# A change to a kernel

A Trainium2 kernel in raw Bass. Each change is traced through the code before it is run; then its result is given, and at the end why.

## The inputs

From the reference program:

~~~python
D_MODEL = 1024
BATCH = 1
SEQ = 512
DEPTH = 2
GRID_W = 64
CTX_LEN = 256
HEAD_DIM = 64
D_CONV = 512
CONV_K = 31
NA_HEADS = 8
NA_MAX_ROWS = 8
NA_COLS = 16
WA_HEADS = 8
WA_KV_HEADS = 2
WA_WINDOW = 128
WA_BLOCK = 128
ROPE_BASE = 10000.0
EPS = 1e-6
D_NA = NA_HEADS * HEAD_DIM
D_WA = WA_HEADS * HEAD_DIM
D_WA_KV = WA_KV_HEADS * HEAD_DIM
SPLIT_SIZES = (2 * D_CONV, D_CONV, D_NA, D_NA, D_NA, D_NA, D_WA, D_WA_KV, D_WA_KV, D_WA, 3 * D_MODEL)
D_IN = sum(SPLIT_SIZES)
SPLIT_POINTS = tuple(int(v) for v in np.cumsum(SPLIT_SIZES)[:-1])
SPLIT_STARTS = (0,) + SPLIT_POINTS
N_MIXERS = 2
LRU_WIDTH = 1280
LRU_BLOCKS = 10
LRU_BLOCK_W = LRU_WIDTH // LRU_BLOCKS
LRU_CONV = 4
LRU_C = 8.0
N_HEADS = 16
N_KV = 4
GROUP = N_HEADS // N_KV
N_BRANCH = 3
CMP_BLOCK = 32
CMP_STRIDE = 16
CMP_HIDDEN = 256
SEL_BLOCK = 64
N_SELECT = 8
WINDOW = 512
Q_BLOCK = 64
FORCED_BONUS = 1e4
NEG = -1e30
Q_COLS = N_HEADS * HEAD_DIM
KV_COLS = 2 * N_KV * HEAD_DIM
D_FF = 3072
FFN_CONV = 3
def setup_inputs(seed=0):
    out = dict(first_inputs(seed))
    for name, value in second_inputs(seed + 1).items():
        if name != "x":
            out[name + "_2"] = value
    return out
def setup_inputs(seed=0):
    import zlib
    import numpy as np
    out = dict(_drawn_inputs(seed))
    spreads = {}
    factors = {'norm_g': 8.0,
     'b_ada': 3.615,
     'conv_b': 8.0,
     'cln_g': 8.0,
     'cln_b': 8.0,
     'na_q_norm': 8.0,
     'na_k_norm': 8.0,
     'na_rpb': 8.0,
     'wa_q_norm': 8.0,
     'wa_k_norm': 8.0,
     'wa_sink': 8.0,
     'lru_gate_b_2': 180.096,
     'nsa_cmp_b1_2': 64.0,
     'ffn_conv_b_2': 30.648,
     'lru_norm_g_2': 64.0,
     'lru_conv_b_2': 64.0,
     'lru_gate_w_2': 47.424,
     'lru_a_param_2': 62.04,
     'nsa_norm_g_2': 8.0,
     'nsa_w_in_2': 3.337,
     'nsa_cmp_pos_2': 8.0,
     'nsa_cmp_w1_2': 5.437,
     'nsa_cmp_w2_2': 4.496,
     'nsa_w_out_2': 3.132,
     'ffn_norm_g_2': 8.0,
     'lru_w_in_2': 8.0,
     'lru_conv_w_2': 8.0,
     'lru_w_out_2': 8.0}
    for name, (base, spread) in spreads.items():
        noise = np.random.default_rng([zlib.crc32(name.encode()), seed]).standard_normal(out[name].shape)
        drawn = base * np.exp(spread * noise) if base else spread * noise
        out[name] = jnp.asarray(drawn.astype(out[name].dtype))
    for name, factor in factors.items():
        out[name] = (out[name] * factor).astype(out[name].dtype)
    return out
~~~

## The kernel

This version passes the check below. Parts that the changes do not touch are left out, as marked.

~~~python
import math
from contextlib import ExitStack
import numpy as np
import concourse.bass as bass
from concourse import mybir
F32 = mybir.dt.float32
F32R = mybir.dt.float32r
ALU = mybir.AluOpType
ACT = mybir.ActivationFunctionType
AX = mybir.AxisListType
S = 512
NCTX = 256
NT = S + NCTX
# ... lines 14 to 17 left out
NSPL = 3
# ... lines 19 to 33 left out
SM_N = _n
# ... lines 35 to 48 left out
        self.count, self.latest, self.at, self.seen = {}, {}, {}, {}
# ... lines 50 to 56 left out
    def did(self, name, *keys, by=1):
        n = self.count[name] = self.count.get(name, 0) + by
        self.latest[name.split("_")[0]] = (name, n)
        for k in keys:
            self.at.setdefault(k, []).append((name, n))
        return self.sem(name), by
# ... lines 63 to 65 left out
    def due(self, who, *keys):
        need, seen = {}, self.seen.setdefault(who, {})
        for k in listed(keys):
            for name, n in (self.known[k] if self.known is not None else ()):
                if n > seen.get(name, 0):
                    need[name] = seen[name] = n
        return [(self.sem(name), n) for name, n in sorted(need.items())]
# ... lines 73 to 76 left out
        self.slot, self.after = {}, {}
    def take(self, name):
        i = self.idle.pop(0)
        self.slot[name], self.after[name] = i, self.free[i]
    def release(self, name, *keys):
        i = self.slot[name]
        assert i not in self.idle
        self.idle.append(i)
        self.free[i] = list(keys)
    def of(self, name):
        return self.slots[self.slot[name]]
    def lend(self, which):
        assert all(i in self.idle for i in which)
# ... lines 90 to 97 left out
        self.banks, self.free, self.held, self.after = banks, free, {}, {}
    def take(self, name, which):
        self.held[name] = which
        self.after[name] = listed([self.free[i] for i in which])
        for i in which:
            self.free[i] = None
# ... lines 104 to 106 left out
    def of(self, name):
        return self.banks[self.held[name][0]]
class Inert:
    def then_inc(self, sem, by): return self
    def wait_ge(self, sem, n): return self
    def matmul(self, *a, **k): return self
    def transpose(self, *a, **k): return self
    def activation(self, *a, **k): return self
# ... lines 115 to 117 left out
    def tensor_scalar(self, *a, **k): return self
    def scalar_tensor_tensor(self, *a, **k): return self
    def tensor_tensor_scan(self, *a, **k): return self
    def tensor_reduce(self, *a, **k): return self
    def tensor_tensor_reduce(self, *a, **k): return self
    def reciprocal(self, *a, **k): return self
    def memset(self, *a, **k): return self
# ... lines 125 to 134 left out
NTK, RX = (NT, S), (R768, R512)
# ... lines 136 to 141 left out
def window(br, t):
    if t >= 4:
# ... lines 144 to 152 stand in the diff
        self.pairs, self.stat = Ring(PS), Ring(STAT)
        self.tmp = self.T_ring = Ring(T)
        self.W, self.wj, self.parts = [], {}, {}
        self.steps, self.sub = {}, {}
        self.orders, self.banks, self.pts = {}, {}, {}
        self.ticks = 0
        self.begin()
        for L in range(2):
# ... lines 161 to 199 left out
    def mod_end(self, L, c):
        self.tmp.take(("row", L, c))
        self.pairs.release(("mod", L, c), ("row", L, c))
        self.pairs.take(("modt", L, c))
        self.tmp.release(("row", L, c), ("modt", L, c))
        self.pairs.release(("modt", L, c), ("modv", L, c))
    def tick(self, n):
        for _ in range(n):
            if self.ticks < 32:
                c, k = divmod(self.ticks, 8)
# ... lines 210 to 217 stand in the diff
            self.pairs.take(("x", i))
# ... lines 219 to 252 left out
    def branch(self, L, br):
        cq, ck, cv, cg = (3584, 4096, 4224, 4352) if br else (1536, 2048, 2560, 3072)
        cm = 4864 + 1024 * (1 + br)
        nt, nst = (6 if L == 0 else 4), len(score_parts(L, br))
        def lin(kind, m, col):
            return [("lin", (kind, L, br, m), k, f"w_in{L}", (col + 128 * m) // 128, 8) for k in range(8)]
        def chain(kind, m):
# ... lines 260 to 267 left out
            if br:
                c[14] = [("rot", nm)]
# ... lines 270 to 299 stand in the diff
                out.append(u)
                if u[0] == "lin" and not br:
                    n += 1
                    if n % every == 0 and taps:
                        out.append(taps.pop())
            return out
        taps = [("taps", L)] * (TAPS[L][0] - 2 * (3 - L) * TAPS[L][1])
        order, late = [], {}
        for ph in range(5):
# ... lines 309 to 319 stand in the diff
            for kind, m, col in chunks:
                for k, v in chain(kind, m).items():
                    at.setdefault(len(steps) + k, []).extend(v)
# ... lines 323 to 326 left out
            if ph and not br:
                at.setdefault(2, []).append(("vt", ("av", L, br, ph - 1)))
                at.setdefault(3, []).append(("vout", ("av", L, br, ph - 1)))
            if ph < 4:
# ... lines 331 to 371 stand in the diff
            assert i in self.pairs.idle
        lent = self.pairs.lend([2, 3])
        p2, p3 = lent.slots
        B = self.banks[L, br] = Banks([p2[:, 0:512], p2[:, 512:1024], p3[:, 0:512], p3[:, 512:1024]],
                                      [lent.free[0], lent.free[0], lent.free[1], lent.free[1]])
        pt = self.pts[L, br] = Ring([0, 1])
        turn, tmp, pairs = 0, self.tmp, self.pairs
        for u in order:
# ... lines 380 to 416 left out
            elif kind == "paev":
                pairs.release(nm, ("yc",) + nm[1:])
                tmp.release((("cm",) + nm[1:], "g"), ("y", L, 1, nm[3]))
            elif kind == "cgev":
# ... lines 421 to 426 stand in the diff
                pairs.take(("mean", L))
# ... lines 428 to 434 left out
                self.rsqrt(("ln", L), ("var", L))
# ... lines 436 to 447 stand in the diff
                turn += 1
                pt.take(u)
                B.release(u, ("ex",) + u[1:])
# ... lines 451 to 457 stand in the diff
            elif kind == "gate":
# ... lines 459 to 485 left out
        nm = ("rx", m)
# ... lines 487 to 601 left out
        steps = [dict(id=("ns", qt, h), qt=qt, nw=128 * qt + 128, nh=nh, h=h)
                 for qt, nh in ((0, 2), (1, 2), (2, 1), (3, 1)) for h in range(0, 16, nh)]
        sring, lent = self.pairs.lend([0, 1, 2]), self.pairs.lend([3])
        p3 = lent.slots[0]
# ... lines 606 to 631 left out
def build(nc, t, out):
    ctx = ExitStack()
    def sb(name, shape, dt=F32, stack=ctx):
        return stack.enter_context(nc.sbuf_tensor(name, shape, dt))
    with ctx:
        X = sb("X", [128, 8, S])
        RAW = [sb(f"RAW{i}", [128, 1024]) for i in range(NRAW)]
        WH = [sb(f"WH{i}", [128, 1024], F32R) for i in range(NSPL)]
        WL = [sb(f"WL{i}", [128, 1024], F32R) for i in range(NSPL)]
        CO = sb("CO", [128, 512])
# ... lines 642 to 644 left out
        STAT = sb("STAT", [128, 8, 8])
        PS = ctx.enter_context(nc.psum_tensor("PS", [128, 4, 1024], F32))
# ... lines 647 to 658 left out
        OO, QA, QB, KA, KB, VV, QG, PT, AGH, AGL = ({} for _ in range(10))
        MKR, IDR, RC, ER, BS, BT = ([None, None] for _ in range(6))
        for L in range(2):
# ... lines 662 to 747 left out
        did, due, here = E.did, E.due, E.here
        P = Plan([PS[:, i, :] for i in range(4)], [STAT[:, i, :] for i in range(8)], T, U)
# ... lines 750 to 752 left out
        def sm(name, a=0, n=None):
            o, w = SM_AT[name]
            return smc(o + a, o + a + (w - a if n is None else n))
# ... lines 756 to 762 left out
        done = {"act": 0, "dve": 0, "pool": 0, "sync": 0}
# ... lines 764 to 923 left out
        def pe_mod_end(pe, L, c):
            row, ps = buf(("row", L, c)), pairs.of(("modt", L, c))
            for w in due("pe", ("row", L, c), pairs.after["modt", L, c], ("co",)):
                pe.wait_ge(*w)
            for m in range(6):
                mm = pe.transpose(ps[:, 4 * m:4 * m + 4], row[0:4, 128 * m:128 * m + 128], ident[0:4, 0:4])
            mm.then_inc(*did("pe_modt", ("modt", L, c)))
        def act_mod_end(act, L, c):
            for w in due("act", ("mm", L, c, 7), was(("row", L, c))):
                act.wait_ge(*w)
            act.activation(buf(("row", L, c))[0:4, 0:NT], pairs.of(("mod", L, c))[0:4, 0:NT], ACT.Copy).then_inc(*did("act_row", ("row", L, c)))
        def dve_mod_end(dve, L, c):
            p3 = pairs.of(("modt", L, c))[:, 0:24].rearrange("p (m q) -> p m q", m=6)
            dst = MODS[L][:, 6 * c:6 * c + 6, :]
            for w in due("dve", ("modt", L, c), ("sm",)):
                dve.wait_ge(*w)
            dve.tensor_tensor(dst, p3[:, :, 0:2], sm(f"b_ada{L}", 6 * c, 6).unsqueeze(2).broadcast_to([128, 6, 2]), ALU.add).then_inc(*did("dve_mod", ("modb", L, c)))
            for w in due("dve", ("modb", L, c)):
                dve.wait_ge(*w)
            dve.tensor_tensor(dst, dst, p3[:, :, 2:4], ALU.add).then_inc(*did("dve_mod", ("modv", L, c), ("mods", L)))
# ... lines 944 to 981 left out
        def dve_softplus(dve):
# ... lines 983 to 1014 left out
            dve.tensor_tensor(C8[:, 5, :], C8[:, 5, :], C8[:, 4, :], ALU.add).then_inc(*did("dve_c8", ("c8c",)))
# ... lines 1016 to 1018 left out
        def ticks():
            return iter([(c, k) for c in range(4) for k in range(8)])
        def pe_tick(pe, it, n):
            for c, k in [x for x in (next(it, None) for _ in range(n)) if x]:
# ... lines 1023 to 1025 left out
                for q, wt in enumerate((WH[j % NSPL], WL[j % NSPL])):
# ... lines 1027 to 1044 stand in the diff
            return lambda k: (HH[L][:, k, :], HL[L][:, k, :])
# ... lines 1046 to 1145 left out
        NM = STAT[:, :, :].rearrange("p a b -> p (a b)")
# ... lines 1147 to 1158 left out
        def ranges_of(L, kind):
            return R768 if kind in ("ak", "av") else RX[L]
        def tokens(L, kind):
# ... lines 1162 to 1169 stand in the diff
            return [("sc", L, br, p, 1, len(score_parts(L, br)) - 1)] + ([("sk", L, br, p, 1)] if br else [])
# ... lines 1171 to 1174 left out
        def pe_step(pe, L, u):
            nm, k, n = u[1], u[2], u[5]
            ps, j = pairs.of(nm), P.wj[nm, 0]
            hi, lo = WH[j % NSPL], WL[j % NSPL]
# ... lines 1179 to 1192 left out
        def pe_attn(pe, L, br):
            here("pe", ("attn", L, br))
            B, it = P.banks[L, br], ticks()
            for u in P.orders[L, br]:
# ... lines 1197 to 1212 left out
                elif u[0] in ("ln1", "lnv"):
# ... lines 1214 to 1219 stand in the diff
            nm = u[1]
            if u[0] == "nrm2":
# ... lines 1222 to 1226 left out
                mm.then_inc(*did("pe_nrm", (nm, "sum")))
            else:
                for w in due("pe", (nm, "y"), pairs.after[nm, "p3"]):
                    pe.wait_ge(*w)
                pe.matmul(pairs.of((nm, "p3"))[:, 0:S], rmat, buf((nm, "q"))[:, 0:S], start=True, stop=True).then_inc(*did("pe_nrm", (nm, "rot")))
        def pe_values(pe, nm):
# ... lines 1233 to 1235 left out
            for i in range(6):
# ... lines 1237 to 1259 stand in the diff
            mm.then_inc(*did("pe_row", ("rowt",) + u[1:]))
        def pe_scores(pe, L, br, u, B):
# ... lines 1262 to 1266 left out
            for key, q0, n, c in parts:
# ... lines 1268 to 1273 left out
                tiles = range(q0 // 128, (q0 + n) // 128) if br and key < S else ()
# ... lines 1275 to 1280 left out
            mm.then_inc(*did("pe_sc", ("sc",) + u[1:]))
# ... lines 1282 to 1288 stand in the diff
                for w in due("pe", ("ex",) + u[1:], (("av", L, br, 0 if br else p), "out"), ("vone", L, br), B.after["o", L, br, p, f] if k == 0 else None):
# ... lines 1290 to 1292 left out
                first = i == 0 if ctx_q else k == 0
                end = (i == 1 if ctx_q else k == last and i == len(parts[k]) - 1) and not br
                mm = pe.matmul(dst, VV[L, br][:, b, 64 * g:64 * g + 128], src, start=first, stop=end)
            mm.then_inc(*did("pe_pv", ("pv",) + u[1:]))
        def pe_sink(pe, L, br, u):
            p, f = u[3:]
            at = 64 + 32 * f
            pick = CO[at:at + 1, 192:320] if slot(br, p, f) else CO[at:at + 1, 256:384]
# ... lines 1301 to 1307 stand in the diff
                act.wait_ge(*w)
            act.activation(KB[L, br][64:65, :, :].rearrange("p s (a n) -> p (s a) n", n=128), ones[64:65, :].unsqueeze(1).broadcast_to([1, 12, 128]), ACT.Copy).then_inc(*did("act_mk", ("kone", L, br)))
            if br:
# ... lines 1311 to 1313 left out
                act.activation(MKR[L][:, :], PT[L, 1][0][:, 0:256], ACT.Copy).then_inc(*did("act_mk", ("masks", L)))
        def act_attn(act, L, br):
# ... lines 1316 to 1322 stand in the diff
                if u[0] == "lin":
# ... lines 1324 to 1329 left out
                elif u[0] in ("ln1", "ln2", "ln3", "ln4"):
# ... lines 1331 to 1336 stand in the diff
                    act.activation(CSG[L][:, nm[3], :], pairs.of(nm)[:, 0:ntk], ACT.Silu).then_inc(*did("act_gate", ("cgs", L, nm[3])))
# ... lines 1338 to 1349 left out
                elif u[0] in ("gev", "mgev"):
# ... lines 1351 to 1353 left out
                    if nm not in tail:
# ... lines 1355 to 1360 stand in the diff
                    p, f, k = u[3:]
                    n = sum(x[2] for x in score_parts(L, br)[k])
                    biased = not br and 2 <= k < 4
                    R = P.pts[L, br]
                    for w in due("act", ("ba" if biased else "sc",) + u[1:], R.after[u], ("masks", L) if br else ("attn", L, br)):
                        act.wait_ge(*w)
                    act.activation(PT[L, br][R.of(u)][:, 0:n], B.of(u)[:, 0:n], ACT.Exp).then_inc(*did("act_ex", ("ex",) + u[1:]))
                elif u[0] == "split":
# ... lines 1369 to 1371 left out
                    for dst, src in gated(L, br, AGH[L, br][:, m, :], OO[L, br][:, m, :]):
                        for w in due("act", ("gated", L, br, m, 0), ("gated", L, br, m, 1), ("attnout", L, br)):
                            act.wait_ge(*w)
                        act.activation(dst, src, ACT.Copy).then_inc(*did("act_g", (nm, "hi")))
# ... lines 1376 to 1397 left out
        def act_out(act, L, br, nm):
# ... lines 1399 to 1401 left out
            A, B_ = (KA[L, br], KA[L, br]) if kind == "ak" else (QA[L, br], QB[L, br])
            to = [(A[0:64, 0, 0:n], 0, "h0"), (A[0:64, 1, 0:n], 64, "h1"), (B_[64:128, 0, 0:n], 0, "d0") if kind == "ak" else (B_[0:64, 1, 0:n], 64, "d1")]
            for dst, at, key in to:
                for w in due("act", done_, scores_read(L, br, p - 1), ("attn", L, br)):
                    act.wait_ge(*w)
                act.activation(dst, y[at:at + 64, 0:n], ACT.Copy).then_inc(*did("act_st", (nm, key), (nm, "out")))
        def act_rows(act, L, br, u, B):
            p, f, half = u[3:]
            a0, n = (512, 256) if half else (0, 512)
            row = QB[L, br][64:65, f, a0:a0 + n]
# ... lines 1412 to 1425 stand in the diff
            last = ("sk", L, br, p, f) if br else ("pv", L, br, p, f, len(score_parts(L, br)) - 1)
            for w in due("act", last, ("attn", L, br)):
# ... lines 1428 to 1431 left out
            act.activation(r, r, ACT.Exp, scale=-1.0).then_inc(*did("act_fin", ("r0",) + u[1:]))
        def dve_attn(dve, L, br, tg):
# ... lines 1434 to 1437 left out
            for u in P.orders[L, br]:
# ... lines 1439 to 1447 left out
                elif u[0] == "set":
# ... lines 1449 to 1461 stand in the diff
                    dve_rotate(dve, L, nm)
                elif u[0] == "out":
                    dve_out(dve, L, br, nm)
                elif u[0] == "vout":
# ... lines 1466 to 1468 left out
                    dve.tensor_copy(dst, pairs.of((nm, "t"))[:, 0:NT].rearrange("p (b g d) -> p b g d", b=6, g=2)).then_inc(*did("dve_vt", (nm, "out")))
                elif u[0] == "max":
                    dve_max(dve, L, br, u, B)
                elif u[0] == "st":
                    if not br and 2 <= u[5] < 4:
# ... lines 1474 to 1476 left out
                        dve.tensor_tensor(ps, ps, BT[L][:, c:c + 512], ALU.add).then_inc(*did("dve_ba", ("ba",) + u[1:]))
                elif u[0] == "fin":
                    dve_fin(dve, L, br, u)
                elif u[0] == "split":
# ... lines 1481 to 1483 left out
                    for (dst, src), (hi, _) in zip(gated(L, br, AGL[L, br][:, m, :], OO[L, br][:, m, :]), gated(L, br, AGH[L, br][:, m, :].bitcast(F32), OO[L, br][:, m, :])):
                        for w in due("dve", (nm, "hi"), ("gated", L, br, m, 0), ("gated", L, br, m, 1), ("attnout", L, br)):
                            dve.wait_ge(*w)
# ... lines 1487 to 1493 stand in the diff
                    m, by, key = nm[3], ("cm" if u[0] == "paev" else "mg",) + nm[1:], "yc" if u[0] == "paev" else "yp"
# ... lines 1495 to 1500 left out
                    dve.tensor_tensor(Y[L][:, m, :], Y[L][:, m, :], sg, ALU.add).then_inc(*did("dve_y", ("y", L, 1 + br, m)))
# ... lines 1502 to 1527 left out
        def dve_rotate(dve, L, nm):
# ... lines 1529 to 1535 left out
            dve.tensor_tensor(q0[:, 0:S], q0[:, 0:S], b[:, 0:S], ALU.add).then_inc(*did("dve_q", (nm, "y2")))
        def dve_out(dve, L, br, nm):
            kind, p, n = nm[0], nm[3], tokens(L, nm[0])
            y = buf((nm, "q"))
            if kind == "ak":
                A, B_ = KA[L, br], KB[L, br]
                to = [(B_[0:64, 0, 0:n], 0, A[0:64, 0, 0:n], "h0"), (B_[0:64, 1, 0:n], 64, A[64:128, 1, 0:n], "p1")]
            else:
                A, B_ = QA[L, br], QB[L, br]
                to = [(A[64:128, 0, 0:n], 0, A[0:64, 0, 0:n], "h0"), (A[64:128, 1, 0:n], 64, B_[64:128, 1, 0:n], "p1")]
            for dst, at, hi, key in to:
                for w in due("dve", (nm, key), scores_read(L, br, p - 1), ("attn", L, br)):
# ... lines 1548 to 1570 stand in the diff
            den, r = sums(L, br, u)
            for w in due("dve", ("r0",) + u[1:]):
                dve.wait_ge(*w)
            dve.tensor_tensor(den, den, r, ALU.mult).then_inc(*did("dve_fin", ("r1",) + u[1:]))
            for w in due("dve", ("r1",) + u[1:]):
                dve.wait_ge(*w)
# ... lines 1577 to 1583 stand in the diff
            for w in due("pool", ("attn", L, br)):
                pool.wait_ge(*w)
# ... lines 1586 to 1592 stand in the diff
                    kind, p, n = nm[0], nm[3], tokens(L, nm[0])
                    y = buf((nm, "q"))
                    to = [(KA[L, br][64:128, 1, 0:n], 64, "p1")] if kind == "ak" else [(QB[L, br][64:128, 1, 0:n], 64, "p1"), (QB[L, br][0:64, 0, 0:n], 0, "p0")]
                    for dst, at, key in to:
                        for w in due("pool", (nm, "y2") if br else (nm, "y"), scores_read(L, br, p - 1), ("pool", L, br, turn)):
                            pool.wait_ge(*w)
                        turn += 1
# ... lines 1600 to 1608 stand in the diff
                    p, f = u[3:]
                    sg = buf((("ag", L, br, p), "g"))[64 * f:64 * f + 64, :]
                    o = OO[L, br][64 * f:64 * f + 64, p, :]
                    both_ = [(by_col(o[:, 0:S]), natural(sg[:, 0:S]))] + ([(o[:, S:ntk], sg[:, S:ntk])] if ntk > S else []) if not br else [(o[:, 0:ntk], sg[:, 0:ntk])]
                    for dst, src in both_:
                        for w in due("pool", ("fin",) + u[1:], (("ag", L, br, p), "g"), ("pool", L, br, turn)):
# ... lines 1615 to 1625 stand in the diff
            sp_loads(sp, P.wj[("ak", L, 1, 0), 0] + 2)
            for w in due("sync", ("attn", L, 1)):
                sp.wait_ge(*w)
            sp.dma_start(RC[L][:, :], t["rope"][:, :]).then_inc(*did("q_rc", ("rope", L), by=16))
            sp.dma_start(PT[L, 1][0][:, 0:256], t["wmask"][:, :]).then_inc(*did("q_mk", ("wmask", L), by=16))
        def sp_lru(sp):
# ... lines 1632 to 1634 left out
            sp.dma_start(SM[:, :], t["sm"][:, SM_1:]).then_inc(*did("q_sm2", ("sm2",), by=16))
# ... lines 1636 to 2324 left out
                            dve.scalar_tensor_tensor(OT[qt][:, c:c + 64], ps[:, o:o + 64], sv[:, k:k + 1], OT[qt][:, c:c + 64], ALU.mult, ALU.add).then_inc(*did("dve_fin", ("fin", s["id"]), *([] if b else [("fo", s["id"], j)])))
# ... lines 2326 to 2429 left out
        done.update(act=0, dve=0, pool=0, sync=0)
# ... lines 2431 to 2479 left out
    keys = (np.arange(512) - 64) % 512
# ... lines 2481 to 2507 left out
    sm = np.zeros((128, SM_N), np.float32)
# ... lines 2509 to 2554 left out
~~~

## The check

Each version is built for the chip and then run in the instruction-level simulator with its race detector on. The run must end, and the outputs must be finite and agree with the reference within bounds. A version can fail by a data race, a semaphore race, a deadlock, NaN or inf, wrong values, a read of memory that it has not written, or a refusal by the build. The simulator fills memory that was never written with NaN and refuses most reads of bytes that still belong to an earlier tile.

## Change 1, to the kernel above

~~~diff
--- before.py
+++ after.py
@@ -144,9 +144,12 @@
         return []
     if br:
         lo, hi = max(t - 1, 0), min(t + 2, 4)
-        return [(128 * lo, 128 * (hi - lo), 512)]
+        return [(128 * lo, 128 * (hi - lo), 128)]
     return [(384, 128, 0), (0, 128, 128)] if t == 3 else [(128 * t, 256, 0)]
 TAPS = ((124, 6), (62, 3))
+HOLDS = ((2, 2, 3), (3, 3, 3))
+def maxima(L, br):
+    return [(0,), (1,), (2,), (3,)] + ([(-1,)] if br else []) + ([(4, 5)] if L == 0 else [])
 SLOPES = [float(np.float32(2.0 ** (-8.0 * (h + 1) / 16))) for h in range(16)]
 class Plan:
     def __init__(self, PS, STAT, T, U):
@@ -210,8 +213,6 @@
                 if k == 0:
                     self.pairs.take(("mod", 1, c))
                 self.chunk(("mod", 1, c, k), 0, ("w_ada1", 8 * c + k, 0, 768, 2))
-                if k == 7:
-                    self.mod_end(1, c)
                 self.ticks += 1
     def begin(self):
         for i in range(6):
@@ -270,30 +271,35 @@
                 c[15] = [("rot2", nm)]
             return c
         def heads(p):
-            out = []
-            for f in range(2):
-                out += [("max", L, br, p, f, t) for t in range(nt)]
-                out += [("tr", L, br, p, f, half) for half in range(2 if L == 0 else 1)]
+            first = [("max", L, br, p, 0, j) for j in range(len(maxima(L, br)))]
+            second = [("max", L, br, p, 1, j) for j in range(len(maxima(L, br)))]
+            rows = [[("tr", L, br, p, f, half) for half in range(2 if L == 0 else 1)] for f in range(2)]
+            def used(f, among):
+                out = []
                 for i in range(nst + 1):
                     if i < nst:
                         out.append(("st", L, br, p, f, i))
+                    if i == 1 and br:
+                        out.append(("es", L, br, p, f))
                     if i:
-                        out.append(("pv", L, br, p, f, i - 1))
-                if br:
-                    out.append(("sink", L, br, p, f))
-                out.append(("fin", L, br, p, f))
-                if not br:
-                    out.append(("gate", L, br, p, f))
-            return out
+                        out += [("pv", L, br, p, f, i - 1)] + among[i - 1:i]
+                return out + among[nst:] + ([("sink", L, br, p, f)] if br else []) + [("fin", L, br, p, f)] + ([] if br else [("gate", L, br, p, f)])
+            a, b, c = HOLDS[L]
+            return first + [None] * a + rows[0] + [None] * b + used(0, second) + [None] * a + rows[1] + [None] * c + used(1, [])
         def woven(steps, at, first, last, extra):
-            out, n, done = [], len(steps), 0
+            hold = sum(u is None for u in extra)
+            held = min(1.0, 0.6 * (last - first) / max(hold, 1))
+            each = (last - first - held * hold) / max(len(extra) - hold, 1)
+            when, t, n = {}, first, len(steps)
+            for u in extra:
+                t += held if u is None else each
+                if u is not None:
+                    when.setdefault(min(n, int(t + 0.5)), []).append(u)
+            out = []
             for i in range(n):
-                out.append(steps[i])
-                out += at.pop(i + 1, [])
-                want = len(extra) * max(0, min(i + 1, last) - first) // (last - first)
-                out += extra[done:want]
-                done = want
-            return out + extra[done:], {k - n: v for k, v in at.items()}
+                out += [steps[i]] + at.pop(i + 1, []) + when.pop(i + 1, [])
+            assert not when
+            return out, {k - n: v for k, v in at.items()}
         def tapped(units, every):
             out, n = [], 0
             for u in units:
@@ -309,11 +315,11 @@
             if ph == 0:
                 chunks = [("ak", 0, ck), ("aq", 0, cq), ("av", 0, cv)]
             elif ph < 4 and br:
-                chunks = [("aq", ph, cq), ("ag", ph - 1, cg)] + ([("mg", ph - 2, cm)] if ph > 1 else [])
+                chunks = [("aq", ph, cq), ("ag", ph - 1, cg), ("mg", ph - 1, cm)]
             elif ph < 4:
                 chunks = [("ak", ph, ck), ("aq", ph, cq), ("ag", ph - 1, cg), ("av", ph, cv)]
             elif br:
-                chunks = [("ag", 3, cg), ("mg", 2, cm)]
+                chunks = [("ag", 3, cg), ("mg", 3, cm)]
             else:
                 chunks = [("mg", 0, cm), ("ag", 3, cg), ("mg", 1, cm), ("mg", 2, cm)]
             steps, at = [], {k: list(v) for k, v in late.items()}
@@ -331,41 +337,48 @@
                 to = [("out", ("aq", L, br, ph))]
                 if not br or ph == 0:
                     to = [("out", ("ak", L, br, ph))] + to
-                at.setdefault(n - (6 if ph and not br else 0), []).extend(to)
-            first = 7 if ph == 1 else 4 if br else 1
-            last = n if ph == 4 else n - (1 if br else 7)
+                at.setdefault(n - (0 if ph == 0 else 3 if br else 6), []).extend(to)
+            first = 6 if ph == 1 else 2 if br else 1
+            last = n if ph == 4 else n - (3 if br else 6)
             made, late = woven(steps, at, first, last, heads(ph - 1) if ph else [])
-            order += tapped(made, 2 if L == 0 else 4) + ([("gate", L, br, ph - 1, f) for f in range(2)] if ph and br else [])
+            order += tapped(made, 3 if L == 0 else 5) + ([("gate", L, br, ph - 1, f) for f in range(2)] if ph and br else [])
         assert not late
         order += [("split", ("ag", L, br, m)) for m in range(4)]
-        tick = [("tick", L)] if L == 0 else []
+        ticks = iter(range(32 if L == 0 and not br else 0))
+        def beside(steps):
+            out = steps[0:3]
+            if (i := next(ticks, None)) is not None:
+                if i and i % 8 == 0:
+                    out += [("modend", L, i // 8 - 1)]
+                steps = steps + [("tick", L, i)]
+            return out + steps[3:]
         def merge(m):
             return lin("mg", m, cm) + [("mgev", ("mg", L, br, m))]
         def proj(m):
             nm = ("pj", L, br, m)
             return [("lin", nm, k, f"w_proj_{'c' if br else 'b'}{L}", m, 4) for k in range(4)] + [("pjev", nm)]
         if br:
-            order += merge(3)
+            order += merge(4)
             for m in range(8):
-                order += proj(m) + (merge(m + 4) if m < 4 else [])
+                order += proj(m) + (merge(m + 5) if m < 3 else [])
                 order += [("yhl", L, k) for k in range(2 * m - 8, 2 * m - 6) if k >= 0]
             return order
         tail = merge(3)
         for m in range(8):
-            tail += proj(m) + tick + (merge(m + 4) + tick if m < 4 else [])
+            tail += beside(proj(m)) + (beside(merge(m + 4)) if m < 4 else [])
         order += tapped(tail, 2) + taps
         conv = [[("ln1", L)], [("lnv", L)], [("ln2", L)], [("ln3", L), ("ln4", L, 0), ("ln4", L, 1), ("ln4", L, 2)]]
         for m in range(4):
             steps = lin("cg", m, 1024)
-            order += steps[0:2] + conv[m] + steps[2:] + [("cgev", ("cg", L, br, m))] + tick
+            order += beside(steps[0:2] + conv[m] + steps[2:] + [("cgev", ("cg", L, br, m))])
         order += [("ln4", L, 3)]
         for m in range(9):
             if m < 8:
-                order += lin("cm", m, 4864) + [("mgev", ("cm", L, br, m))] + tick
+                order += beside(lin("cm", m, 4864) + [("mgev", ("cm", L, br, m))])
             if m:
                 nm = ("pa", L, br, m - 1)
-                order += [("lin", nm, k, f"w_proj_a{L}", m - 1, 4) for k in range(4)] + [("paev", nm)] + tick
-        return order
+                order += beside([("lin", nm, k, f"w_proj_a{L}", m - 1, 4) for k in range(4)] + [("paev", nm)])
+        return order + ([("modend", L, 3)] if L == 0 else [])
     def attn(self, L, br):
         order = self.orders[L, br] = self.branch(L, br)
         for i in (2, 3):
@@ -421,6 +434,8 @@
                 pairs.release(nm, ("cgs", L, nm[3]))
             elif kind == "tick":
                 self.tick(1)
+            elif kind == "modend":
+                self.mod_end(1, u[2])
             elif kind == "split" and nm[3] == 0:
                 pairs.give_back([2, 3], [listed(B.free[0:2]), listed(B.free[2:4])])
             elif kind == "ln1":
@@ -436,12 +451,13 @@
             elif kind == "ln3":
                 tmp.release((("ln", L), "y"), ("lny", L, 3))
             elif kind == "max":
-                B.take(u, ((2, 3), (0, 1))[turn % 2] if br else ((2,), (3,), (0,), (1,))[turn % 4])
+                B.take(u, (2 + turn % 2,))
                 B.release(u, ("mx",) + u[1:])
                 turn += 1
             elif kind == "tr":
-                B.take(u, (2 + u[5],))
+                B.take(u, (2 + turn % 2,))
                 B.release(u, ("row",) + u[1:])
+                turn += 1
             elif kind == "st":
                 p, f, k = u[3:]
                 B.take(u, (2 + (turn % 2),))
@@ -451,7 +467,7 @@
             elif kind == "pv":
                 p, f, k = u[3:]
                 if k == 0:
-                    B.take(("o", L, br, p, f), (0, 1))
+                    B.take(("o", L, br, p, f), (0, 1) if L == 0 else (f,))
                 pt.release(("st",) + u[1:], ("pv",) + u[1:])
             elif kind == "fin":
                 B.release(("o",) + u[1:], ("fin",) + u[1:])
@@ -1027,18 +1043,12 @@
                     for a0, n_, o in R768:
                         mm = pe.matmul(ps[0:4, o:o + n_], C4[:, k, :], wt[:, a0:a0 + n_], start=(k == 0 and q == 0), stop=(k == 7 and q == 1))
                 mm.then_inc(*did("pe_mod", ("mm", 1, c, k), ("wfree", j)))
-                if k == 7:
-                    pe_mod_end(pe, 1, c)
         def act_tick(act, it, n):
             for c, k in [x for x in (next(it, None) for _ in range(n)) if x]:
                 act_split(act, ahead(("mod", 1, c, k)))
-                if k == 7:
-                    act_mod_end(act, 1, c)
         def dve_tick(dve, it, n):
             for c, k in [x for x in (next(it, None) for _ in range(n)) if x]:
                 dve_split(dve, ahead(("mod", 1, c, k)))
-                if k == 7:
-                    dve_mod_end(dve, 1, c)
         def nothing(*a):
             return None
         def hsrc(L):
@@ -1162,8 +1172,8 @@
             return NT if kind in ("ak", "av") else NTK[L]
         def slot(br, p, f):
             return p // 2 if br else f
-        def wide(B, u):
-            return PS[:, 3 if B.held[u][0] == 2 else 2, :]
+        def out_bank(L, f):
+            return PS[:, 2, 512 * f:512 * f + S] if L else PS[:, 2, 0:NT]
         def scores_read(L, br, p):
             if p < 0:
                 return [("attn", L, br)]
@@ -1214,6 +1224,8 @@
                     pe_ln(pe, L, u)
                 elif u[0] == "tick":
                     pe_tick(pe, it, 1)
+                elif u[0] == "modend":
+                    pe_mod_end(pe, 1, u[2])
                 elif u == ("split", ("ag", L, br, 0)):
                     here("pe", ("attnout", L, br))
         def pe_norm(pe, L, br, u):
@@ -1237,23 +1249,32 @@
                 mm = pe.transpose(ps[:, 128 * i:128 * i + 128], vf[:, 128 * i:128 * i + 128], ident)
             mm.then_inc(*did("pe_vt", (nm, "t")))
         def pe_max(pe, L, br, u, B):
-            p, f, t_ = u[3:]
-            q, s = QA[L, br][:, f, 128 * t_:128 * t_ + 128], slot(br, p, f)
-            ps, win = wide(B, u) if br else B.of(u), window(br, t_)
+            p, f, j = u[3:]
+            tiles, s, ps = maxima(L, br)[j], slot(br, p, f), B.of(u)
+            q, keys = [QA[L, br][:, f, 128 * t_:128 * t_ + 128] for t_ in range(NTK[L] // 128)], KA[L, br][:, s, :]
             for w in due("pe", queries_by(L, br, p), B.after[u], ("masks", L) if br else None):
                 pe.wait_ge(*w)
-            for k0, n, c in win:
-                pe.matmul(ps[:, c:c + n], q, KA[L, br][:, s, k0:k0 + n], start=True, stop=not br)
-                if br:
-                    if t_ > 0:
+            if tiles == (-1,):
+                for t_ in range(4):
+                    mm = pe.matmul(ps[:, 128 * t_:128 * t_ + 128], q[t_], keys[:, 640:NT], start=True, stop=True)
+            elif tiles == (4, 5):
+                for t_ in tiles:
+                    mm = pe.matmul(ps[:, 256 * t_ - 1024:256 * t_ - 768], q[t_], keys[:, S:NT], start=True, stop=True)
+            else:
+                t_, = tiles
+                for k0, n, c in window(br, t_):
+                    pe.matmul(ps[:, c:c + n], q[t_], keys[:, k0:k0 + n], start=True, stop=not br)
+                    if br and t_ > 0:
                         pe.matmul(ps[:, c:c + 128], IDR[L][:, :], MKR[L][:, 128:256], start=False, stop=t_ == 3)
-                    if t_ < 3:
+                    if br and t_ < 3:
                         pe.matmul(ps[:, c + n - 128:c + n], IDR[L][:, :], MKR[L][:, 0:128], start=False, stop=True)
-            pe.matmul(ps[:, 256:512], q, KA[L, br][:, s, S:NT], start=True, stop=True).then_inc(*did("pe_max", ("ms",) + u[1:]))
+                a, n = (0, 128) if br else (256, 256)
+                mm = pe.matmul(ps[:, a:a + n], q[t_], keys[:, S:S + n], start=True, stop=True)
+            mm.then_inc(*did("pe_max", ("ms",) + u[1:]))
         def pe_rows(pe, L, br, u, B):
             p, f, half = u[3:]
             tiles = range(4, 6) if half else range(4)
-            for w in due("pe", [("mx", L, br, p, f, t_) for t_ in tiles], ("mxs", L, br, p, f) if br else None, B.after[u]):
+            for w in due("pe", ("mxs", L, br, p, f, half) if br else [("mx", L, br, p, f, j) for j in ((4,) if half else range(4))], B.after[u]):
                 pe.wait_ge(*w)
             for i, t_ in enumerate(tiles):
                 mm = pe.transpose(B.of(u)[0:1, 128 * i:128 * i + 128], NM[:, 32 * f + t_:32 * f + t_ + 1], ident)
@@ -1282,7 +1303,7 @@
         def pe_mix_values(pe, L, br, u, B):
             p, f, k = u[3:]
             parts = score_parts(L, br)
-            o, pt = PS[:, 2, :], PT[L, br][P.pts[L, br].of(("st",) + u[1:])]
+            o, pt = out_bank(L, f), PT[L, br][P.pts[L, br].of(("st",) + u[1:])]
             last = len(parts) - (2 if L == 0 else 1)
             for i, (key, q0, n, c) in enumerate(parts[k]):
                 b, g = key // 128, slot(br, p, f)
@@ -1301,7 +1322,7 @@
             for half, (a0, n, c) in enumerate(RX[L]):
                 for w in due("pe", [("es", L, br, p, f, h) for h in range(2 if L == 0 else 1)], ("co",)):
                     pe.wait_ge(*w)
-                mm = pe.matmul(PS[:, 2, a0:a0 + n], pick, ER[L][half][at:at + 1, 0:n], start=False, stop=True)
+                mm = pe.matmul(out_bank(L, f)[:, a0:a0 + n], pick, ER[L][half][at:at + 1, 0:n], start=False, stop=True)
             mm.then_inc(*did("pe_pv", ("sk",) + u[1:]))
         def act_set(act, L, br):
             for w in due("act", ("attn", L, br), ("co",)):
@@ -1316,7 +1337,7 @@
             ntk, it = NTK[L], ticks()
             here("act", ("attn", L, br))
             B = P.banks[L, br]
-            tail = [("mg", L, br, m) for m in range(3, 8)] + [("cm", L, br, m) for m in range(8)]
+            tail = [("mg", L, br, m) for m in range(3 + br, 8)] + [("cm", L, br, m) for m in range(8)]
             act.preload_act_table_set("natural_log_exp_and_others")
             for u in P.orders[L, br]:
                 nm = u[1]
@@ -1331,6 +1352,8 @@
                     act_ln(act, L, u)
                 elif u[0] == "tick":
                     act_tick(act, it, 1)
+                    if u[2] % 8 == 7:
+                        act_mod_end(act, 1, u[2] // 8)
                 elif u[0] == "cgev":
                     for w in due("act", ("lin", nm), [(("ag", L, br, m), "lo") for m in range(4)]):
                         act.wait_ge(*w)
@@ -1355,6 +1378,8 @@
                         act.preload_act_table_set("natural_log_exp_and_others")
                 elif u[0] == "tr":
                     act_rows(act, L, br, u, B)
+                elif u[0] == "es":
+                    act_sink(act, L, br, u)
                 elif u[0] == "fin":
                     act_fin(act, L, br, u)
                 elif u[0] == "st":
@@ -1412,14 +1437,17 @@
             for w in due("act", ("rowt",) + u[1:], (("aq", L, br, p), "out")):
                 act.wait_ge(*w)
             act.activation(row, B.of(u)[0:1, 0:n], ACT.Copy, scale=-1.0).then_inc(*did("act_row", ("row",) + u[1:]))
-            if br:
-                for w in due("act", ("row",) + u[1:]):
+        def act_sink(act, L, br, u):
+            p, f = u[3:]
+            for half, (a0, n, c) in enumerate(RX[L]):
+                row = QB[L, br][64:65, f, a0:a0 + n]
+                for w in due("act", ("row", L, br, p, f, half)):
                     act.wait_ge(*w)
-                act.activation(ER[L][half][64 + 32 * f:65 + 32 * f, 0:n], row.bitcast(F32), ACT.Exp, bias=sm(f"sink{L}", 2 * p + f, 1)[64:65, :]).then_inc(*did("act_row", ("es",) + u[1:]))
+                act.activation(ER[L][half][64 + 32 * f:65 + 32 * f, 0:n], row.bitcast(F32), ACT.Exp, bias=sm(f"sink{L}", 2 * p + f, 1)[64:65, :]).then_inc(*did("act_row", ("es", L, br, p, f, half)))
         def sums(L, br, u):
             p, f = u[3:]
             g = slot(br, p, f)
-            return PS[64 - 64 * g:128 - 64 * g, 2, 0:NTK[L]], OO[L, br][64 * f:64 * f + 64, p, 0:NTK[L]]
+            return out_bank(L, f)[64 - 64 * g:128 - 64 * g, :], OO[L, br][64 * f:64 * f + 64, p, 0:NTK[L]]
         def act_fin(act, L, br, u):
             p, f = u[3:]
             den, r = sums(L, br, u)
@@ -1449,13 +1477,14 @@
                     for w in due("dve", ("sm",), ("attn", L, br)):
                         dve.wait_ge(*w)
                     dve.tensor_scalar(QG[L, br][:, :], sm(f"wa_q{L}" if br else f"na_q{L}"), 0.125, None, ALU.mult).then_inc(*did("dve_qg", ("qg", L, br)))
-                    dve.memset(NM, 0.0).then_inc(*did("dve_qg", ("nmz", L, br)))
                 elif u[0] == "taps":
                     next(tg)
                 elif u[0] in ("ln1", "ln2", "ln3", "ln4"):
                     dve_ln(dve, L, u)
                 elif u[0] == "tick":
                     dve_tick(dve, it, 1)
+                elif u[0] == "modend":
+                    dve_mod_end(dve, 1, u[2])
                 elif u[0] == "nrm3":
                     dve_norm(dve, L, br, nm)
                 elif u[0] == "rot2":
@@ -1487,7 +1516,7 @@
                         dve.tensor_tensor(dst, src, hi, ALU.subtract).then_inc(*did("dve_g", (nm, "lo")))
                 elif u[0] == "pjev" and not br:
                     m = nm[3]
-                    for w in due("dve", ("lin", nm), (("mg",) + nm[1:], "g"), ("attnout", L, br), [("tap", 0, i, 30) for i in range(3)] if L == 0 else None):
+                    for w in due("dve", ("lin", nm), (("mg",) + nm[1:], "g"), ("attnout", L, br), [("tap", 0, i, 30) for i in range(m - 4)] if L == 0 else None):
                         dve.wait_ge(*w)
                     dve.tensor_tensor(Y[L][:, m, :], buf((("mg",) + nm[1:], "g"))[:, 0:ntk], pairs.of(nm)[:, 0:ntk], ALU.mult).then_inc(*did("dve_y", ("y", L, 0, m)))
                 elif u[0] in ("pjev", "paev"):
@@ -1548,23 +1577,28 @@
                     dve.wait_ge(*w)
                 dve.tensor_tensor(dst, y[at:at + 64, 0:n], hi.bitcast(F32), ALU.subtract).then_inc(*did("dve_st", (nm, "out")))
         def dve_max(dve, L, br, u, B):
-            p, f, t_ = u[3:]
-            nt = 6 if L == 0 else 4
-            mx = NM[:, 32 * f + t_:32 * f + t_ + 1]
-            for w in due("dve", ("ms",) + u[1:], ("nmz", L, br), ("stab", L, 2 * p + f) if t_ < 4 and not br else None):
-                dve.wait_ge(*w)
+            p, f, j = u[3:]
+            tiles, ps = maxima(L, br)[j], B.of(u)
+            t_ = tiles[0]
+            for w in due("dve", ("ms",) + u[1:], ("stab", L, 2 * p + f) if t_ < 4 and not br else None):
+                dve.wait_ge(*w)
+            mx = NM[:, 32 * f:32 * f + 16]
             if t_ < 4 and not br:
-                ps = B.of(u).rearrange("p (a n) -> p a n", a=2)
-                kind_ = (0, 1, 1, 2)[t_]
-                dve.tensor_tensor_reduce(ps, ps, BS[L][:, kind_:4:3 - kind_, :], 1.0, -1e38, ALU.add, ALU.max, mx).then_inc(*did("dve_mx", ("mx",) + u[1:]))
-                return
-            ps = wide(B, u) if br else B.of(u)
-            end = 512 + sum(x[1] for x in window(br, t_))
-            dve.tensor_reduce(mx, ps[:, 256:end], AX.X, ALU.max).then_inc(*did("dve_mx", ("mx",) + u[1:]))
-            if br and t_ == nt - 1:
-                for w in due("dve", [("mx", L, br, p, f, i) for i in range(nt)]):
-                    dve.wait_ge(*w)
-                dve.tensor_scalar(NM[:, 32 * f:32 * f + nt], NM[:, 32 * f:32 * f + nt], sm(f"sink{L}", 2 * p + f, 1), None, ALU.max).then_inc(*did("dve_mx", ("mxs", L, br, p, f)))
+                p3, kind_ = ps.rearrange("p (a n) -> p a n", a=2), (0, 1, 1, 2)[t_]
+                dve.tensor_tensor_reduce(p3, p3, BS[L][:, kind_:4:3 - kind_, :], 1.0, -1e38, ALU.add, ALU.max, mx[:, t_:t_ + 1]).then_inc(*did("dve_mx", ("mx",) + u[1:]))
+            elif t_ < 0:
+                dve.tensor_reduce(mx[:, 8:12], ps.rearrange("p (a n) -> p a n", a=4), AX.X, ALU.max).then_inc(*did("dve_mx", ("mx",) + u[1:]))
+                for w in due("dve", [("mx", L, br, p, f, i) for i in range(5)]):
+                    dve.wait_ge(*w)
+                dve.scalar_tensor_tensor(mx[:, 0:4], mx[:, 0:4], sm(f"sink{L}", 2 * p + f, 1), mx[:, 8:12], ALU.max, ALU.max).then_inc(*did("dve_mx", ("mxs", L, br, p, f, 0)))
+            elif t_ == 4:
+                dve.tensor_reduce(mx[:, 4:6], ps.rearrange("p (a n) -> p a n", a=2), AX.X, ALU.max).then_inc(*did("dve_mx", ("mx",) + u[1:]))
+                if br:
+                    for w in due("dve", ("mx",) + u[1:]):
+                        dve.wait_ge(*w)
+                    dve.tensor_scalar(mx[:, 4:6], mx[:, 4:6], sm(f"sink{L}", 2 * p + f, 1), None, ALU.max).then_inc(*did("dve_mx", ("mxs", L, br, p, f, 1)))
+            else:
+                dve.tensor_reduce(mx[:, t_:t_ + 1], ps[:, 0:128 + window(br, t_)[0][1]], AX.X, ALU.max).then_inc(*did("dve_mx", ("mx",) + u[1:]))
         def dve_fin(dve, L, br, u):
             p, f = u[3:]
             g = slot(br, p, f)
@@ -1577,7 +1611,7 @@
             dve.scalar_tensor_tensor(r, den, -2.0, r, ALU.add, ALU.mult).then_inc(*did("dve_fin", ("r2",) + u[1:]))
             for w in due("dve", ("r2",) + u[1:]):
                 dve.wait_ge(*w)
-            dve.scalar_tensor_tensor(r, PS[64 * g:64 * g + 64, 2, 0:NTK[L]], -1.0, r, ALU.mult, ALU.mult).then_inc(*did("dve_fin", ("fin",) + u[1:]))
+            dve.scalar_tensor_tensor(r, out_bank(L, f)[64 * g:64 * g + 64, :], -1.0, r, ALU.mult, ALU.mult).then_inc(*did("dve_fin", ("fin",) + u[1:]))
         def pool_attn(pool, L, br):
             ntk = NTK[L]
             here("pool", ("attn", L, br))
@@ -1586,7 +1620,8 @@
             pool.memset(VV[L, br][:, :, 64:128], 1.0).then_inc(*did("pool_set", ("vone", L, br), ("pool", L, br, 0)))
             turn, it = 0, ticks()
             if not br:
-                pool_bias(pool, L, 0, [("attn", L, br)], [("attn", L, br)])
+                pool_bias_by_query(pool, L, 0, ("attn", L, br))
+                pool_bias_by_key(pool, L, 0, ("attn", L, br))
             for u in P.orders[L, br]:
                 nm = u[1]
                 if u[0] == "out":
@@ -1600,9 +1635,10 @@
                         pool.tensor_copy(dst, y[at:at + 64, 0:n]).then_inc(*did("pool_st", (nm, key), (nm, "out"), ("pool", L, br, turn)))
                 elif u[0] == "tick":
                     pool_split(pool, [x for x in [next(it, None)] if x])
+                elif u[0] == "max" and not br and u[5] == 3 and (u[3], u[4]) != (3, 1):
+                    pool_bias_by_query(pool, L, 2 * u[3] + u[4] + 1, [("mx", L, br, u[3], u[4], j) for j in range(4)])
                 elif u[0] == "st" and not br and u[5] == 3 and (u[3], u[4]) != (3, 1):
-                    h = 2 * u[3] + u[4]
-                    pool_bias(pool, L, h + 1, [("mx", L, br, h // 2, h % 2, t_) for t_ in range(4)], [("ba", L, br, u[3], u[4], k) for k in (2, 3)])
+                    pool_bias_by_key(pool, L, 2 * u[3] + u[4] + 1, [("ba", L, br, u[3], u[4], k) for k in (2, 3)])
                 elif u == ("split", ("ag", L, br, 0)):
                     here("pool", ("attnout", L, br))
                 elif u[0] == "gate":
@@ -1615,11 +1651,12 @@
                             pool.wait_ge(*w)
                         turn += 1
                         pool.tensor_tensor(dst, dst, src, ALU.mult).then_inc(*did("pool_g", ("gated", L, br, p, f), ("pool", L, br, turn)))
-        def pool_bias(pool, L, h, freed_s, freed_t):
-            for w in due("pool", freed_s):
+        def pool_bias_by_query(pool, L, h, freed):
+            for w in due("pool", freed):
                 pool.wait_ge(*w)
             pool.dma_start(BS[L][:, :, :], t[f"bs{L}"][h, :, :].rearrange("p (k n) -> p k n", k=4)).then_inc(*did("q_bs", ("stab", L, h), by=16))
-            for w in due("pool", freed_t):
+        def pool_bias_by_key(pool, L, h, freed):
+            for w in due("pool", freed):
                 pool.wait_ge(*w)
             pool.dma_start(BT[L][:, :], t[f"bt{L}"][h, :, :]).then_inc(*did("q_bt", ("btab", L, h), by=16))
         def sp_attn(sp, L):
~~~

### Trace

1. The hunks, in order.
   - `window` (br): PSUM column 512 becomes 128. `HOLDS` and `maxima` are new.
   - `Plan.tick` drops `mod_end`.
   - `heads` and `woven` reorder units, with new "es" units and `None` holds. f=1 maxima now run inside f=0's scores.
   - `chunks` (br): mg moves one phase earlier. The "out" index and `first`/`last` change, and tap spacing goes 2/4 to 3/5.
   - `beside` adds ("tick", L, i) and ("modend", L, c).
   - Banks: max, tr and st alternate banks 2 and 3. "o" takes bank f when L=1.
   - `pe_max`, `pe_rows`, `sums`, `dve_max` and `dve_fin` are rewritten, `act_sink` is new, taken out of `act_rows`, and the memset of `NM` is removed.
   - `pjev` waits on fewer taps. `pool_bias` is split in two.

2. Maxima, br. Tile t_ writes context keys 512..639 to columns 0:128 and the window to 128 onward. The window has 256 keys for t_=0 and 3, else 384, so it ends at 512 at most. DVE reduces `ps[:, 0:128 + window(br, t_)[0][1]]`, exactly the columns written. Unit (-1,) writes keys 640..767 as four blocks of 128, reduced into `mx[:, 8:12]`. Unit (4,5) writes 0:256 and 256:512. Within a bank the window matmul starts, the masks accumulate, and only then does the context matmul start. The Trainium skill's PSUM page says a start clears a whole bank's bits, not its data; nothing accumulates afterwards, so the sums survive.

3. Indices. For br, j=0..3 are tiles, j=4 is (-1,), and j=5 is (4,5) at L=0. `range(5)` in the wait before `scalar_tensor_tensor` covers j=0..4, its own producer included. Without br, (4,5) is j=4, matching `((4,) if half else range(4))` in `pe_rows`. The "mxs" keys end in 0 and 1, and `pe_rows` waits on `half`.

4. Is the removed memset missed? `pe_rows` reads one column, `32 * f + t_`, with t_ up to 5, or up to 3 at L=1. Each is written under "mx" or "mxs". Columns 8:12 are written before the `scalar_tensor_tensor`. No other use of "nmz" is printed, and `dve_max` drops its own. Closed.

5. Banks. Max, tr and st each take `2 + turn % 2` and release with "mx", "row" or "ex"; `pe_max` waits `B.after[u]`. Could f=1's PV meet f=0's finish at L=1? `out_bank` is `PS[:, 2, 512 * f:512 * f + S]`, bank f, and "o" takes (f,). DVE reading bank 0 and PE writing bank 1 do not collide. At L=0, (0,1) is held until "fin". Closed.

6. Sink. Order in `used`: st0, st1, es, pv0, ..., sink. `act_sink` waits "row" per half. Could it overwrite `ER` while the previous p's sink reads it? Row (p+1,f) needs "rowt", issued on PE after sink (p,f), and the skill's TensorE page says matmuls complete in program order. Closed. Whether `pe_scores` waits on "row" is in left-out lines.

7. Ticks. The tail gives 12 besides (0..11), conv 12..15, cm/pa 16..31: 32 in all. Modends 0, 1, 2 fall in besides 8 (proj 4), 16 (cm 0) and 24 (pa 3), after three lins; the last is appended. `act_mod_end` runs at tick 7, 15, 23, 31, before the plan takes its "row" slot. Could the slot's free key lie between on ACT? Only lins lie between, except ("ln4", L, 3) after tick 15. The slot released under ("lny", L, 3) joins the end of an oldest-first list at ln3, so it is taken only if every other idle slot has gone. The mod pair is released at modend, before tick 8 takes the next.

8. Bias tables. BS for h+1 loads at max j=3 of h, after mx 0..3 of h. BT loads at st 3 after ba 2 and 3. f=1's max 0 follows pv0 of f=0, and its BS load was issued at the unit (p,0,3), earlier in Pool order. Max (p,0,3) and st (p,0,3) precede gate (p,0), so a gate waiting for ag holds back no table that (p,1) needs.

9. Does "out" precede units it depends on? It sits at n-3 (br) or n-6, and `last` is now the same index. `woven` emits `at.pop(i + 1, [])` before `when.pop(i + 1, [])`, so units with t >= last-0.5 follow "out". ACT and DVE wait there on `scores_read`: the last "sc" of f=1, and "sk" if br.
   - Without br, n=32, last=26. At L=0 the biased parts 2 and 3 plus two context parts and one context-query part suggest 5. Non-hold units are then 5+2+17+2+12=38, with 9 holds, span 20 in phase 1, each=11/38=0.29. Two units follow "out": fin and gate. "sc" needs neither.
   - With br, L=0, phase 1: n=24, first 6, last 21, 9 holds of 1.0, each=6/(22+4·nst). Walking back from the end: fin, sink, pv(last), pv(last-1), st(last). If st(last) followed "out", its exp on ACT would stand behind a wait for "sk", which needs that exp: a deadlock. At nst=6, each=6/46=0.130, so st(last) is 0.52 before `last` and lands on 20, ahead of "out". At nst=7 it is 0.48 and lands on 21, behind.

10. Which nst holds? `score_parts` is left out. Context keys fill two parts of 512 columns and context queries one. The window blocks have 256, 384, 384 and 256 queries; the two of 256 fit one bank, giving three parts and nst=6. `parts[k]` is a list of several pieces, which supports packing but does not prove it. With 6, the remaining pv and sink need only exps and "es" issued earlier on ACT, so "sk" arrives. Phase 2 has span 19, each=10/46=0.217, three units behind. L=1: each=6/(18+4·nst), 0.158 at 5, st(last) 0.63 back.

11. Is "out" after aq's rotation? The old phase 1 had 16 steps and "out" at 16, so rot2 at 15 counts from the chunk's start. Now "out" is at 21. Closed.

12. mg for br: 0..3 in phases, then `merge(4)`, then 5..7 via `m < 3`: eight, and `tail` starts at 4. Before proj 0, five mg slots are live instead of four. The size of `T` is left out.

13. Taps. pjev m=5, 6, 7 waits chunks 0, 0-1, 0-2. With 36 taps earlier, 48 in the phases (8+10·4) and over 30 by pjev 6, tap 93 is issued well before pjev 7, so no self-wait. The relation of Y to the conv rows is not printed; the cumulative form fits rows 5..7 alone overlapping.

14. Weighing. No certain fault appears. Riskiest is the "out" placement of step 9: a deadlock if the br parts number seven, closed at six by st(last) landing on index 20. Next come the temporary ring's size and the tap aliasing. The forecast is a pass, with a deadlock as the main alternative.

Verdict before the run: it passes the check (chance of passing: 66 in 100).

### Result

The version passed the check. It also gave the right result on a Trainium2 chip.

## Why change 1 passed

A near version deadlocked:

~~~text
DeadlockException: Deadlock detected!
simulate(): machine quiescent with 52 timeline(s) still parked — deadlock:
  core 0 I-16879: parked on SemWait { wait: SyncWait { sync_type: semaphore, id: 104, ant_name: Some("s_pe_lin"), wait_mode: sem_ge_imm, wait_value: Some(31), wait_reg: None }, receive_overhead_ns: 4 }
  core 0 I-21414: parked on SemWait { wait: SyncWait { sync_type: semaphore, id: 159, ant_name: Some("s_dve_tap"), wait_mode: sem_ge_imm, wait_value: Some(186), wait_reg: None }, receive_overhead_ns: 11 }
[cut]
~~~

From that version to this one:

~~~diff
--- before.py
+++ after.py
@@ -1517,5 +1517,5 @@
                 elif u[0] == "pjev" and not br:
                     m = nm[3]
-                    for w in due("dve", ("lin", nm), (("mg",) + nm[1:], "g"), ("attnout", L, br), [("tap", 0, i, 30) for i in range(3)] if L == 0 else None):
+                    for w in due("dve", ("lin", nm), (("mg",) + nm[1:], "g"), ("attnout", L, br), [("tap", 0, i, 30) for i in range(m - 4)] if L == 0 else None):
                         dve.wait_ge(*w)
                     dve.tensor_tensor(Y[L][:, m, :], buf((("mg",) + nm[1:], "g"))[:, 0:ntk], pairs.of(nm)[:, 0:ntk], ALU.mult).then_inc(*did("dve_y", ("y", L, 0, m)))
~~~

The tightest place is DVE waiting for taps that DVE itself issues later. At L=0 without br, `TAPS` gives 124 taps, of which `TAPS[L][0] - 2 * (3 - L) * TAPS[L][1]` = 88 go into this order; the other 36 are in left-out lines and must lie earlier if `ln1` is to find the taps done. With `tapped(made, 3 if L == 0 else 5)` the phases carry 8+10·4 = 48. `tapped(tail, 2)` adds 6 by the end of the 12 lins before pjev 0 (`merge(3)` and `proj(0)`), which makes 90. Taps (0..2, 30) are likely the first 3·31 = 93.

The near version named all three at every pjev, and `due` emits such a wait only at the first, so pjev 0 stood on DVE before three taps it needed: a cycle on one in-order queue. Its message fits: `s_dve_tap` at 186 = 2·93, likely two increments per tap. The `s_pe_lin` wait is likely another instruction stuck behind it.

Here `range(m - 4)` is empty up to m=4, and m=5, 6, 7 need 31, 62 and 93 taps. By pjev 7, 72 lins of the tail give 36 taps and a total of 120. The old spacing of 2 gave 36+12+16·4 = 112 before the tail, which protected the old wait. The rule, that a wait must not need work later on its own queue, comes from the code and the message.

The trace in hindsight. The forecast was right. Step 13 decided it: its counts of 36 and 48 hold, and it closed the self-wait at pjev 7. It did not count pjev 0, where 90 of 93 taps show why the wait had to be narrowed, and step 14 ranked "out" placement first instead. Steps 10, 12 and 13 rested on left-out lines: the six parts, the size of `T`, and which Y rows overlap the conv rows. The pass settles that no such deadlock, slot shortage or race occurred, and the chip gave right values; the exact part count and overlap stay unprinted.

To carry over. When a change spaces interleaved work further apart on an engine, recount how much of it has been issued before the first wait on it from that same engine, not only before the last one.
